# A change to a kernel

A Trainium2 kernel in Tile. Each change is traced through the code before it is run; then its result is given, and at the end why.

## The inputs

From the reference program:

~~~python
D_MODEL = 1024
BATCH = 1
SEQ = 256
DEPTH = 2
GRID_W = 64
CTX_LEN = 256
N_EVEN = (DEPTH + 1) // 2
N_ODD = DEPTH // 2
N_MOD = 6
EPS = 1e-6
FOURIER_HEADS = 4
FOURIER_HEAD_DIM = D_MODEL // 8
FOURIER_WIDTH = FOURIER_HEADS * FOURIER_HEAD_DIM
CONV_HEADS = 4
CONV_WIDTH = D_MODEL // 2
CONV_K = 3
EVEN_IN = FOURIER_WIDTH + 3 * CONV_WIDTH
EVEN_MIX = FOURIER_WIDTH + CONV_WIDTH
POOL_WINDOWS = (2, 4, 8, 16)
POOL_GROUPS = 4
POOL_GROUP_DIM = D_MODEL // 8
POOL_WIDTH = POOL_GROUPS * POOL_GROUP_DIM
HEAD_DIM = 64
N_Q_HEADS = (D_MODEL // 2) // HEAD_DIM
N_KV_HEADS = N_Q_HEADS // 4
Q_PER_KV = N_Q_HEADS // N_KV_HEADS
ATTN_WIDTH = N_Q_HEADS * HEAD_DIM
KV_WIDTH = N_KV_HEADS * HEAD_DIM
ODD_IN = POOL_WIDTH + ATTN_WIDTH + 2 * KV_WIDTH
ODD_MIX = POOL_WIDTH + ATTN_WIDTH
WINDOW = 128
BLOCK = 128
ROPE_THETA = 10000.0
N_EXPERTS = 16
N_GROUPS = 4
EXPERTS_PER_GROUP = N_EXPERTS // N_GROUPS
TOP_K = 2
D_EXPERT = D_MODEL // 2
_drawn_inputs = setup_inputs
def setup_inputs(seed: int = 0) -> dict:
    key = jax.random.key(seed)
    ks = jax.random.split(key, 24)
    f32 = jnp.float32
    nrm = lambda k, shape, s: jax.random.normal(k, shape, f32) * s
    D = D_MODEL
    return {
        "x": nrm(ks[0], (BATCH, SEQ, D), 1.0),
        "c": nrm(ks[1], (BATCH, D), 1.0),
        "ctx": nrm(ks[2], (BATCH, CTX_LEN, D), 1.0),
        "c_ctx": nrm(ks[3], (D,), 1.0),
        "ada_w": nrm(ks[4], (DEPTH, D, N_MOD * D), 0.5 * D ** -0.5),
        "ada_b": nrm(ks[5], (DEPTH, N_MOD * D), 0.02),
        "norm_mix_g": 1.0 + nrm(ks[6], (DEPTH, D), 0.02),
        "norm_ffn_g": 1.0 + nrm(ks[7], (DEPTH, D), 0.02),
        "even_w_in": nrm(ks[8], (N_EVEN, D, EVEN_IN), D ** -0.5),
        "even_conv_w": nrm(ks[9], (N_EVEN, CONV_K, CONV_WIDTH), CONV_K ** -0.5),
        "even_w_out": nrm(ks[10], (N_EVEN, EVEN_MIX, D), EVEN_MIX ** -0.5),
        "odd_w_in": nrm(ks[11], (N_ODD, D, ODD_IN), D ** -0.5),
        "odd_pool_w": nrm(ks[12], (N_ODD, POOL_GROUPS, POOL_GROUP_DIM, POOL_GROUP_DIM), POOL_GROUP_DIM ** -0.5),
        "odd_pool_scale": 1.0 + nrm(ks[13], (N_ODD, POOL_WIDTH), 0.02),
        "odd_sink": nrm(ks[14], (N_ODD, N_Q_HEADS), 0.5),
        "odd_w_out": nrm(ks[15], (N_ODD, ODD_MIX, D), ODD_MIX ** -0.5),
        "router_w": nrm(ks[16], (D, N_EXPERTS), D ** -0.5),
        "router_b": nrm(ks[17], (N_EXPERTS,), 0.01),
        "moe_w_gate": nrm(ks[18], (DEPTH, N_EXPERTS, D, D_EXPERT), D ** -0.5),
        "moe_w_up": nrm(ks[19], (DEPTH, N_EXPERTS, D, D_EXPERT), D ** -0.5),
        "moe_w_down": nrm(ks[20], (DEPTH, N_EXPERTS, D_EXPERT, D), D_EXPERT ** -0.5),
        "final_g": 1.0 + nrm(ks[21], (D,), 0.02),
    }
def setup_inputs(seed=0):
    import zlib
    import numpy as np
    out = dict(_drawn_inputs(seed))
    spreads = {}
    factors = {}
    for name, (base, spread) in spreads.items():
        noise = np.random.default_rng([zlib.crc32(name.encode()), seed]).standard_normal(out[name].shape)
        drawn = base * np.exp(spread * noise) if base else spread * noise
        out[name] = __import__('jax').numpy.asarray(drawn.astype(out[name].dtype))
    for name, factor in factors.items():
        out[name] = (out[name] * factor).astype(out[name].dtype)
    return out
~~~

## The kernel

This version passes the check below. Parts that the changes do not touch are left out, as marked.

~~~python
import math
from contextlib import ExitStack
import concourse.bass as bass
import concourse.tile as tile
from concourse import mybir
from concourse.bass import ds
from concourse._compat import with_exitstack
from concourse.masks import make_identity
F32 = mybir.dt.float32
F32R = mybir.dt.float32r
I32 = mybir.dt.int32
AF = mybir.ActivationFunctionType
OP = mybir.AluOpType
AX = mybir.AxisListType
D = 1024
KD = 8
# ... lines 17 to 21 left out
CAP = 128
# ... lines 23 to 26 left out
NPRE = 2
NPIECE = 5
NAHEAD = 4
NPOOL = 10
NPIN = 4
NTMP = 4
BH = 2
# ... lines 34 to 40 stand in the diff
    def _at(self, j, k):
        w = self.width
        n = 1024 // w
        t = self.pieces[k // n][j]
        return t[:, (k % n) * w:(k % n + 1) * w]
    def h(self, k):
        return self._at(0, k)
    def l(self, k):
        return self._at(1, k)
class Stream:
    def __init__(self, tc, ring, nring, npiece):
        self.tc, self.nc, self.ring = tc, tc.nc, ring
        self.nring, self.npiece = nring, npiece
        self.src, self.key, self.split = [], [], []
        self.tiles, self.parts = {}, {}
# ... lines 56 to 58 left out
        self.free = []
# ... lines 60 to 63 left out
        self.after = {}
        self.upto2 = 0
        self.upto = 1 << 30
    def add(self, key, parts, split):
        i = len(self.key)
        self.key.append(key)
        self.src.append(parts)
        self.split.append(split)
        if split:
# ... lines 73 to 89 left out
    def _release(self, i):
        self.tiles.pop(i)
        o = self.owner.pop(i)
        if o[1]:
            self.free.append(o)
        self.load()
    def _prep(self):
        while self.made < len(self.queue) and self.made - self.freed < self.npiece:
# ... lines 98 to 112 left out
            self.parts.setdefault(i, []).append((hi, lo))
# ... lines 114 to 116 left out
    def take(self, key, width=512):
        i = self.taken
        assert self.key[i] == key, (self.key[i], key)
        self.taken += 1
        if self.split[i]:
            self._prep()
            assert len(self.parts[i]) == 2, (key, self.made, self.freed)
            return Parts(self.parts[i], width)
        return self.tiles[i]
    def half(self):
        self.freed += 1
        self._prep()
    def done(self, i=None):
        i = self.taken - 1 if i is None else i
        if self.split[i]:
            self.parts.pop(i)
            self.freed += 1
            self._prep()
        else:
            self._release(i)
            self._prep()
@with_exitstack
def backbone(ctx: ExitStack, tc: tile.TileContext, I, out, dbg=None):
    nc = tc.nc
    dbg = dbg or {}
    V, S, G, T, Q = nc.vector, nc.scalar, nc.gpsimd, nc.tensor, nc.sync
    cp = ctx.enter_context(tc.tile_pool(name="cp", bufs=1))
    ring = ctx.enter_context(tc.tile_pool(name="ring", bufs=1))
    sm = ctx.enter_context(tc.tile_pool(name="sm", bufs=2))
    rs = ctx.enter_context(tc.tile_pool(name="rs", bufs=1))
    psum = ctx.enter_context(tc.tile_pool(name="psum", bufs=1, space=bass.MemoryType.PSUM))
    dram = ctx.enter_context(tc.tile_pool(name="dram", bufs=1, space=bass.MemoryType.DRAM))
    def phase(name):
        return tc.tile_pool(name=name, bufs=1, reuse_waits="tile")
    def mm_t():
        return psum.tile([128, 512], F32, name="mm", tag="mm", bufs=4)
    def y_t():
        return psum.tile([128, 512], F32, name="yp", tag="yp", bufs=2)
    def tr_t():
        return psum.tile([128, 512], F32, name="tr", tag="tr", bufs=2)
# ... lines 157 to 159 left out
    st = Stream(tc, ring, RING, NPIECE)
    def add_sq(key, w, r0, c0, split=True):
        st.add(key, [(lambda t: t, w[r0:r0 + 512, c0:c0 + 512].rearrange("(k p) f -> p k f", p=128))], split)
    def add_ada(l, i, half):
        for s in range(2):
            add_sq(("ada", l, i, half), I["ada_w"][l], s * 512, i * D + half * 512, False)
# ... lines 166 to 168 left out
    def add_quarter(l, i, q):
        v = I["ada_w"][l][:, i * D + q * 256:i * D + q * 256 + 256].rearrange("(k p) f -> p k f", p=128)
        st.add(("adaq", l, i, q), [(lambda t: t.rearrange("p a b -> p (a b)").rearrange("p (k f) -> p k f", f=256), v)],
               False)
    ewi, ewo = I["even_w_in"][0], I["even_w_out"][0]
    owi, owo = I["odd_w_in"][0], I["odd_w_out"][0]
    EV = (0, 1024, 1536, 512)
    def add_ei(b, s):
# ... lines 177 to 184 stand in the diff
        if q == 0:
            add_ei(1, 0)
            add_ei(0, 0)
    add_ei(0, 1)
    add_ei(1, 1)
    EO = [("ei", 2, 0), ("ei", 2, 1), ("ei", 3, 0), ("ei", 3, 1), ("eo", 0, 0), ("eo", 0, 1), ("eo", 1, 0), ("eo", 1, 1)]
    a_it = iter(ADA_EVEN)
    def some(it, n):
        return [next(it) for _ in range((1, 2, 1, 2, NEVEN > 6, NEVEN > 7, NEVEN > 8, NEVEN > 9)[n])]
    for n, (kind, b, s) in enumerate(EO):
        for p in some(a_it, n):
            add_ada(*p)
# ... lines 197 to 200 left out
    for p in ADA_ROUTE:
        add_ada(*p)
    SOLO = [plan.count("S") for plan in PLAN]
    UNITS = []
    for plan, n in zip(PLAN, SOLO):
        solo, pairs = iter(range(n)), iter(range(n, NE, 2))
        UNITS.append([(next(solo),) if x == "S" else (lambda p: (p, p + 1))(next(pairs)) for x in plan])
    ids = [cp.tile([1, NE], I32, name=f"ids{l}") for l in range(2)]
    which = {}
    def expert(l, p):
        if p < 2:
            return slice(p, p + 1)
# ... lines 213 to 233 left out
    for p in ADA_ODD[:NPRE]:
        add_ada(*p)
    add_cols(("oq",), owi, 512)
    st.add(("okv",), [(lambda t: t.rearrange("p a b -> p (a b)").rearrange("p (k f) -> p k f", f=256),
                       owi[:, 1024:1280].rearrange("(k p) f -> p k f", p=128))], True)
    add_cols(("op",), owi, 0)
    for p in ADA_ODD[NPRE:]:
        add_ada(*p)
    for half in range(2):
        add_sq(("oo", half), owo, 0, half * 512)
# ... lines 244 to 251 stand in the diff
    small = ExitStack()
    vp = small.enter_context(phase("vp"))
    vc = vp.tile([16, 128], F32, name="vc")
    S.dma_start(vc[0:8], I["c"].rearrange("b (k p) -> (b k) p", p=128))
    S.dma_start(vc[8:16], I["c_ctx"].rearrange("(k p) -> k p", p=128))
    H = [cp.tile([128, D], F32, name=f"H{c}", tag=f"H{c // 2}", bufs=2) for c in range(4)]
    def load_h(c):
        src = (I["x"], I["ctx"])[c // 2][0]
        Q.dma_start(H[c], src[(c % 2) * 128:(c % 2) * 128 + 128])
    load_h(0)
    load_h(1)
    csm = cp.tile([128, C_SEND], F32, name="csm")
    v1 = vp.tile([128, 128], F32, name="v1")
    for t, src in ((csm, I["k_small"]), (v1[0:96], I["ada_b"].rearrange("l (k p) -> (l k) p", p=128)),
# ... lines 266 to 273 left out
    rw = cp.tile([128, KD, NE], F32, name="rw")
# ... lines 275 to 279 left out
    sel2 = csm[:, C_SEL:C_SEL + 2]
    iop = csm[:, C_IOP:C_IOP + 1]
    idk = csm[:, C_IDT:C_IDT + 4]
    rk4 = csm[:, C_RK:C_RK + 4]
    thr = csm[:, C_THR:C_THR + 4]
    iop2 = csm[:, C_IO2:C_IO2 + 1]
# ... lines 286 to 291 stand in the diff
    V.memset(mhalf, -0.5)
    dum = cp.tile([128, 1], F32, name="dum")
    c1 = cp.tile([128, 128], F32, name="c1")
    c2 = cp.tile([128, 16], F32, name="c2")
    sT = cp.tile([128, KD, 32], F32, name="sT")
    V.memset(sT, 0.0)
    ps = tr_t()
    T.transpose(ps[:, 0:16], vc, idt[0:16, 0:16])
    for j in range(2):
        S.activation(sT[:, :, j], ps[:, 8 * j:8 * j + 8], AF.Silu)
    ps = tr_t()
    T.transpose(ps[:, 0:128], v1, idt)
    V.tensor_copy(c1, ps[:, 0:128])
    idr = cp.tile([128, 128], F32R, name="idr")
    V.tensor_copy(idr, idt)
    small.close()
# ... lines 308 to 310 left out
    def flush():
        while pend:
            pend.pop(0)()
    def ada(l, i, half):
        pa = y_t()
        for s in range(2):
            t = st.take(("ada", l, i, half))
            for j in range(4):
                T.matmul(pa[32 * j:32 * j + 32, :], sT[:, s * 4 + j, :], t[:, j, :],
                         start=(s == 0), stop=(s == 1), skip_group_check=True)
            st.done()
        finish(l, i, half * 4, 4, pa)
    def ada_quarter(l, i, q):
        pa = y_t()
        t = st.take(("adaq", l, i, q)).rearrange("p a b -> p (a b)").rearrange("p (k f) -> p k f", f=256)
        for k in range(KD):
# ... lines 327 to 329 left out
        st.done()
        finish(l, i, q * 2, 2, pa)
    def finish(l, i, k, n, pa):
        part = sm.tile([128, 512], F32, name="part", tag="part", bufs=2)
        S.activation(part[:, 0:n * 128], pa[:, 0:n * 128], AF.Copy)
        flush()
        def fin():
            pc = tr_t()
# ... lines 338 to 343 left out
            if i in (1, 4):
                gc = c1[:, 96 + 8 * l:104 + 8 * l] if i == 1 else c2[:, 8 * l:8 * l + 8]
                V.scalar_tensor_tensor(m, m, 1.0, gc[:, k:k + n, None].to_broadcast([128, n, 2]),
                                       op0=OP.add, op1=OP.mult)
        pend.append(fin)
    def rows(l, i0, i1, ns):
        n = (i1 - i0) * 8
        for s in range(ns):
            pt = tr_t()
            T.transpose(pt[0:n, 0:128], mcol[l][:, i0 * 8:i1 * 8, s], idt)
            rt = sm.tile([32, 128], F32, name="rowt", tag="rowt", bufs=1)
            S.copy(rt[0:n], pt[0:n, 0:128])
            Q.dma_start(mrow[l][s, i0 * 8:i1 * 8], rt[0:n])
    def spread(dst, l, i, s):
        Q.dma_start(dst, mrow[l][s, i * 8:i * 8 + 8].rearrange("k d -> (k d)").partition_broadcast(128))
# ... lines 359 to 362 left out
        S.activation(junk, h, AF.Square, scale=1.0 / 32, accum_out=ss)
# ... lines 364 to 368 left out
        G.tensor_tensor(r, r, mhalf, op=OP.pow)
        return r
    def mm3(o, lh, ll, rh, rl, first, last):
        T.matmul(o, lh, rh, start=first, stop=False)
        T.matmul(o, lh, rl, start=False, stop=False)
        T.matmul(o, ll, rh, start=False, stop=last)
    def split(hi, lo, x, eng):
        i = S.activation(hi, x, AF.Copy)
        eng.tensor_sub(lo, x, hi.bitcast(F32))
        return i
# ... lines 379 to 381 left out
    def route(nch, raw, r, bias):
# ... lines 383 to 388 left out
        st.after[S] = S.activation(aff, lg, AF.Sigmoid).ins
# ... lines 390 to 414 left out
        V.tensor_reduce(mx, gs, axis=AX.X, op=OP.max)
# ... lines 416 to 419 left out
        V.tensor_reduce(mx, og, axis=AX.X, op=OP.max)
# ... lines 421 to 424 left out
        comb = t3(16, "comb")
        V.tensor_mul(comb, oh, aff)
        ws = rs.tile([128, nch], F32, name="ws", tag="ws")
        V.tensor_reduce(ws, comb, axis=AX.X, op=OP.add)
# ... lines 429 to 431 left out
    def positions(nch, oh, n):
# ... lines 433 to 437 left out
        pm = rs.tile([128, nch, n], F32, name="posm", tag="posm")
# ... lines 439 to 452 left out
        for hf in range(2):
# ... lines 454 to 461 left out
    fd = dram.tile([512, D], F32, name="fd")
    with phase("even") as ep:
# ... lines 464 to 467 left out
        def t4k(name, tag, bufs=2):
            return ep.tile([128, D], F32, name=name, tag=tag, bufs=bufs)
        vf = ep.tile([16, 128], F32, name="vf")
        xsb = big("xs", "X").rearrange("p k f -> p (k f)")
        xs = [xsb[:, c * D:(c + 1) * D] for c in range(4)]
# ... lines 473 to 476 left out
        xT = big("xT", "XT")
# ... lines 478 to 537 left out
        st.npiece = 1
# ... lines 539 to 541 left out
        st.npiece = NPIECE
# ... lines 543 to 648 left out
        st.upto = st.key.index(("g", 0, 0)) - 1
# ... lines 650 to 652 left out
        def ffn_in(c):
            s = c // 2
            f = t4k("f", "z")
            for hf in range(2):
                hs = slice(hf * 512, hf * 512 + 512)
# ... lines 658 to 668 left out
        for half in range(2):
            banks = [mm_t() for _ in range(4)]
            hs = slice(half * 512, half * 512 + 512)
            for s in range(2):
# ... lines 673 to 679 left out
                for j in range(1 if s else 2):
                    for c in range(4):
                        cs = slice(c * 128, c * 128 + 128)
                        for k in (range(4) if s else (2 * j, 2 * j + 1)):
                            kk = s * 4 + k
                            mm3(banks[c], mTh[:, kk, cs], mTl[:, kk, cs], w.h(k), w.l(k), kk == 0, kk == 7)
                        if s == 1:
                            add_mod(t2k("am"), H[c][:, hs], banks[c], m2b[c // 2][:, hs], V if half else G)
                            if half:
                                r0.append(rstd_of(H[c], late[:, 0:1024]))
# ... lines 690 to 695 left out
                st.done()
        for c in range(4):
            dump(f"h_even_{c}", H[c])
        m = logits(3)
        ffn_in(2)
        st.npiece, st.limit = 0, st.key.index(("g", 0, 0)) + NAHEAD
        ffn_in(3)
        oh, og, comb = route(4, lg, r0, [lgb[:, c // 2] for c in range(4)])
        pm, pos_m = positions(4, oh, 16)
        dump("f0", fd)
        dump("comb0", comb)
    def mm_unit(o, l, n, name, xh, xl, s, first, last, between=()):
        u = UNITS[l][n]
        w = [st.take((name, l, p)) for p in u]
        i = st.taken - len(u)
        for k in range(4):
            kk = s * 4 + k
            if len(u) == 1:
                mm3(o, xh[:, kk], xl[:, kk], w[0].h(k), w[0].l(k), first and k == 0, last and k == 3)
            else:
                for h in range(2):
                    hs = slice(h * 64, h * 64 + 64)
                    T.matmul(o[hs], xh[:, kk, hs].bitcast(F32), w[h][:, k], start=first and k == 0, stop=last and k == 3,
# ... lines 719 to 721 left out
            if k == 3:
                for h in range(len(u)):
                    st.done(i + h)
# ... lines 725 to 727 left out
    def gu(name, l, n, xh, xl, at={}):
        pp = mm_t()
        def run(fs):
            return lambda: [f() for f in fs]
        for s in range(2):
            mm_unit(pp, l, n, name, xh, xl, s, s == 0, s == 1, [run(at.get(s * 2 + j, ())) for j in range(2)])
        return pp
    def down(pool, l, n, hh, hl, yh, yl):
        for half in range(2):
            pp = y_t()
            mm_unit(pp, l, n, "d", hh, hl, 0, True, True)
            hs = slice(half * 512, half * 512 + 512)
            split(yh[:, hs], yl[:, hs], pp, V)
    def order(l, pool, nch, oh):
        pk = tr_t()
        for c in range(nch):
            T.matmul(pk[0:16, 0:16], one[:, 0:16], oh[:, c], start=(c == 0), stop=(c == nch - 1))
        t16 = lambda n, name: pool.tile([16, n], F32, name=name, tag=name)
        key, kd, kc, place, over, cap = t16(16, "key"), t16(16, "kd"), t16(1, "kc"), t16(1, "place"), t16(1, "over"), t16(1, "cap")
        V.scalar_tensor_tensor(key, pk[0:16, 0:16], 32.0, kb[0:16], op0=OP.mult, op1=OP.add)
        V.tensor_mul(kd, key, idt[0:16, 0:16])
        V.tensor_reduce(kc, kd, axis=AX.X, op=OP.add)
# ... lines 750 to 755 stand in the diff
        V.tensor_scalar(perm, ior[0:16, 0:16], place, None, op0=OP.is_equal)
        pt = tr_t()
        T.matmul(pt[0:1, 0:16], eid[0:16], perm, start=True, stop=True)
        V.tensor_copy(ids[l], pt[0:1, 0:16])
        return perm, cap, over
    def arrange(l, pool, nch, perm, pm, comb, tag):
        n = nch * 128
        pmT = pool.tile([16, n], F32, name="pmT", tag=tag, bufs=2)
        pt = tr_t()
        for c in range(nch):
            T.transpose(pt[0:16, c * 128:(c + 1) * 128], pm[:, c], idt)
        V.tensor_copy(pmT, pt[0:16, 0:n])
        pt = tr_t()
# ... lines 769 to 772 left out
        pt = tr_t()
        for c in range(nch):
            T.transpose(pt[0:16, c * 128:(c + 1) * 128], comb[:, c], idt)
        cbT = pool.tile([16, n], F32, name="cbT", tag=tag, bufs=2)
        V.tensor_copy(cbT, pt[0:16, 0:n])
        pt = tr_t()
# ... lines 779 to 782 left out
        pt = tr_t()
# ... lines 784 to 787 left out
    def spread_ranks(u, rT, n):
        m = 128 // len(u)
        pb = tr_t()
        if len(u) == 1:
            T.matmul(pb[:, 0:n], idr[0:16, u[0]:u[0] + 1].to_broadcast([16, 128]), rT, start=True, stop=True)
        else:
            for h in range(2):
                T.matmul(pb[h * m:h * m + m, 0:n], idt[0:16, u[h]:u[h] + 1].to_broadcast([16, m]), rT.bitcast(F32),
                         start=True, stop=True, skip_group_check=True)
        return pb[:, 0:n], iop if len(u) == 1 else iop2
    def hidden(pool, pg, pu, w):
        sg = pool.tile([128, 512], F32, name="sg", tag="sg", bufs=2)
        S.activation(sg, pg, AF.Silu)
        V.scalar_tensor_tensor(sg, sg, w, pu, op0=OP.mult, op1=OP.mult)
        return sg
    def hid_T(pool, hid, pair):
        pt = tr_t()
        for q in range(4):
            T.transpose(pt[:, q * 128:(q + 1) * 128], hid[:, q * 128:(q + 1) * 128], idt)
# ... lines 807 to 810 left out
        hl = pool.tile([128, 4, 128], F32R, name="hl", tag="hl", bufs=1)
        p4 = pt.rearrange("p (k t) -> p k t", k=4)
        S.activation(hh, p4, AF.Copy)
        V.tensor_sub(hl, p4, hh.bitcast(F32))
        return hh, hl
    def overflow(l, pool, nch, pm, comb, cap, over, load_m5, m5, chunk, tag):
        pt = tr_t()
        T.transpose(pt[0:1, 0:16], over, idt[0:16, 0:16])
        m1 = pool.tile([1, 1], F32, name="ovs", tag="ovs")
        V.tensor_reduce(m1, pt[0:1, 0:16], axis=AX.X, op=OP.max)
        mi = pool.tile([1, 1], I32, name="ovi", tag="ovi")
        V.tensor_scalar(mi, m1, -float(CAP), 0.0, op0=OP.add, op1=OP.max)
        reg = nc.values_load(mi[0:1, 0:1], min_val=0, max_val=1024)
        def body():
# ... lines 825 to 827 left out
            V.tensor_scalar(ce, cap, float(CAP), None, op0=OP.add)
            pc = tr_t()
            T.matmul(pc[:, 0:16], ce.to_broadcast([16, 128]), idt[0:16, 0:16], start=True, stop=True)
            V.tensor_copy(cov[:, 0], pc[:, 0:16])
            for c in reversed(range(nch)):
# ... lines 833 to 841 stand in the diff
                        k = hf * 4 + q
                        T.transpose(pt[:, q * 128:(q + 1) * 128], f[:, k * 128:(k + 1) * 128], idt)
                    V.tensor_copy(fT[:, hf * 4:hf * 4 + 4].rearrange("p k t -> p (k t)"), pt)
                with tc.For_i(0, NE, 1) as e:
                    pg, pu = mm_t(), mm_t()
                    for k in range(KD):
                        for pp, wn, wt in ((pg, "moe_w_gate", "hh"), (pu, "moe_w_up", "hl")):
                            w = pool.tile([128, 512], F32, name="ov_w", tag=wt, bufs=1)
                            S.dma_start(w, I[wn][l, ds(e, 1), k * 128:(k + 1) * 128, :].rearrange("a p f -> (a p) f"))
                            T.matmul(pp, fT[:, k], w, start=(k == 0), stop=(k == KD - 1))
                    sg = pool.tile([128, 512], F32, name="ov_sg", tag="sg", bufs=2)
                    S.activation(sg, pg, AF.Silu)
                    V.tensor_mul(sg, sg, pu)
                    hT = pool.tile([128, 512], F32, name="ov_hT", tag="sg", bufs=2)
                    pt = tr_t()
                    for q in range(4):
                        T.transpose(pt[:, q * 128:(q + 1) * 128], sg[:, q * 128:(q + 1) * 128], idt)
                    V.tensor_copy(hT, pt)
                    py = [y_t(), y_t()]
                    for q in range(4):
                        for hf in range(2):
                            w = pool.tile([128, 512], F32, name="ov_wd", tag=("hh", "hl")[hf], bufs=1)
                            S.dma_start(w, I["moe_w_down"][l, ds(e, 1), q * 128:(q + 1) * 128,
                                                           hf * 512:(hf + 1) * 512].rearrange("a p f -> (a p) f"))
                            T.matmul(py[hf], hT[:, q * 128:(q + 1) * 128], w, start=(q == 0), stop=(q == 3))
                    for hf in range(2):
                        hs = slice(hf * 512, hf * 512 + 512)
                        t = pool.tile([128, 512], F32, name="ov_t", tag="amt", bufs=2)
                        V.scalar_tensor_tensor(t, py[hf], cov[:, c, ds(e, 1)], m5(c)[:, hs], op0=OP.mult, op1=OP.mult)
                        V.tensor_add(H[c][:, hs], H[c][:, hs], t)
        with tc.If(reg > 0):
            body()
    with phase("moe0") as mp:
        xT = {}
        def new_xT(n):
            pair = len(UNITS[0][n]) == 2
            xT[n] = tuple(None if pair and t == "xl" else mp.tile([128, KD, 128], F32R, name=t, tag=t, bufs=2)
                          for t in ("xh", "xl"))
        slw = mp.tile([128, 16], F32, name="slw")
        sli = mp.tile([128, 16], I32, name="sli")
        m5b = mp.tile([128, 2, D], F32, name="m5b")
        new_xT(0)
        xg = [mp.tile([128, D], F32, name=f"xg{j}") for j in range(2)]
        st.more(NTMP, lambda: mp.tile([128, 4, 512], F32, name="w", tag="y8", bufs=4), False)
        st.load()
        for t in xg:
            G.memset(t, 0.0)
        def id_weights(name, cw, n):
            t = mp.tile([128, 4, n, 4], F32R, name=name)
# ... lines 891 to 895 left out
        ranks, idw = pm, id_weights("idw2", comb, 2)
        units = UNITS[0]
        NU = len(units)
        def slots(n):
            u = units[n]
            w = 128 // len(u)
            se = mp.tile([128, 4, 128], F32R, name="se", tag="se", bufs=1)
            pp = tr_t()
            for h, p in enumerate(u):
                hs = slice(h * w, h * w + w)
                for c in range(4):
                    V.tensor_scalar(se[:, c, hs], ior[:, 0:w], ranks[:, c, p:p + 1], None, op0=OP.is_equal)
                for c in range(4):
                    T.matmul(pp[hs, 0:4], se[:, c, hs].bitcast(F32), idw[:, c, p].bitcast(F32), start=(c == 0), stop=(c == 3),
                             skip_group_check=True)
            V.tensor_scalar(sli[:, n:n + 1], pp[:, 0:1], OFF, None, op0=OP.add)
            return V.tensor_reduce(slw[:, n:n + 1], pp[:, 1:3], axis=AX.X, op=OP.add)
        def gather(e):
            return G.indirect_dma_start(out=xg[e % 2], out_offset=None, in_=fd,
                                 in_offset=bass.IndirectOffsetOnAxis(ap=sli[:, e:e + 1], axis=0),
                                 bounds_check=511, oob_is_err=False)
        def xpose(e, hf):
            if hf == 0 and e:
                new_xT(e)
            xh, xl = xT[e]
            pt = tr_t()
            for q in range(4):
                k = hf * 4 + q
                T.transpose(pt[:, q * 128:(q + 1) * 128], xg[e % 2][:, k * 128:(k + 1) * 128], idt)
            fs = slice(hf * 4, hf * 4 + 4)
            if xl is None:
                (V.tensor_copy if hf else S.copy)(xh[:, fs].bitcast(F32).rearrange("p k t -> p (k t)"), pt)
            else:
                split(xh[:, fs], xl[:, fs], pt.rearrange("p (k t) -> p k t", k=4), V)
        slots(0)
        gather(0)
        with tc.issue_after(m.ins):
            for p in ADA_ROUTE[:NA1]:
                ada(*p)
        with tc.issue_after(pos_m.ins):
            for p in ADA_ROUTE[NA1:]:
                ada(*p)
            flush()
        def spread_m5():
            for s in range(2):
# ... lines 941 to 947 stand in the diff
        st.after[G] = g1.ins
        st.upto2 = st.key.index(("g", 0, 0)) + NPIN
        for i in range(st.loaded, st.key.index(("g", 0, 0)) + NPOOL):
            st.behind[i] = g1
        st.load()
        spread_m5()
        warm(AF.Silu)
        xpose(0, 0)
        xpose(0, 1)
        ranks, combS, ranksT = arrange(0, mp, 4, perm, pm, comb, "amt")
        st.limit = st.key.index(("g", 1, UNITS[1][2][0]))
# ... lines 959 to 962 left out
        seT = {}
        def slotsT(n):
            pb, io = spread_ranks(units[n], ranksT, 512)
            if n not in seT:
                t = mp.tile([128, 2, 512], F32R, name="seT", tag="seT", bufs=2)
                i = n - (n + NU) % 2
                seT[i], seT[i + 1] = t[:, 0], t[:, 1]
            V.tensor_scalar(seT[n], pb, io, None, op0=OP.is_equal)
        ys = {}
        def down0(n, hh, hl):
            t = mp.tile([128, 2, D], F32R, name="y8", tag="y8", bufs=4)
            ys[n] = (t[:, 0], t[:, 1])
            down(mp, 0, n, hh, hl, *ys[n])
        def combine_unit(ns, c, half, late=False):
            hs = slice(half * 512, half * 512 + 512)
            pp = mm_t()
            i = 0
            for n in ns:
                for t in ys[n]:
                    T.matmul(pp, seT[n][:, c * 128:(c + 1) * 128], t[:, hs], start=(i == 0), stop=(i == 2 * len(ns) - 1))
                    i += 1
            am = mp.tile([128, 512], F32, name="am", tag="amt", bufs=2)
            if late:
                S.copy(am, pp)
                G.tensor_mul(am, am, m5b[:, c // 2, hs])
                G.tensor_add(H[c][:, hs], H[c][:, hs], am)
            else:
                add_mod(am, H[c][:, hs], pp, m5b[:, c // 2, hs], V if ns[-1] == NU - 1 else G)
        work = []
        def more(n):
            for _ in range(n):
                if work:
                    work.pop(0)()
        def combine(ns, cs=range(4)):
            for c in cs:
                for half in range(2):
                    work.append(lambda c=c, half=half: combine_unit(ns, c, half))
        hT = {}
        def hidT(n, hid):
            hT[n] = hid_T(mp, hid, len(units[n]) == 2)
        n4 = -(-(NU - 4) // 4)
        cuts = [(NU - 4) * j // n4 for j in range(n4 + 1)]
        pg = gu("g", 0, 0, *xT[0])
        for n in range(NU):
# ... lines 1007 to 1011 left out
            if n + 1 < NU:
                at[0].append(lambda: xpose(n + 1, 0))
                at[2].append(lambda: xpose(n + 1, 1))
            at[1].append(lambda: slotsT(n))
            if n + 3 < NU:
                at[3].append(lambda: (slots(n + 3), gather(n + 3)))
            pu = gu("u", 0, n, *xT.pop(n), at)
            hid = hidden(mp, pg, pu, slw[:, n:n + 1])
            if n == NU - 1:
                combine(range(NU - 4, NU - 1), (0, 1))
            if n + 1 < NU:
                at = {p: [lambda: more(1)] for p in range(4)}
                at[2].append(lambda: hidT(n, hid))
                pg = gu("g", 0, n + 1, *xT[n + 1], at)
            else:
                more(8)
                hidT(n, hid)
        st.npiece = NPIECE - 1
        down0(NU - 1, *hT.pop(NU - 1))
        combine([NU - 1], (0, 1))
        more(4)
        xo = {}
        def odd_x(c, x):
            r = rstd_of(H[c], x.bitcast(F32) if c < 2 else x, S)
            S.activation(x.bitcast(F32) if c < 2 else x, H[c], AF.Copy, scale=r)
            xo[c] = x
        for c in range(2):
            t = ("whi", "wlo")[c]
            odd_x(c, ring.tile([128, D], F32R, name=f"x{c}", tag=t, bufs=NPIECE))
        for c in (2, 3):
            for half in range(2):
# ... lines 1043 to 1051 stand in the diff
            return op.tile([128, 512], F32, name=name, tag="t2k", bufs=3)
        aA = [a4k(f"a{p}{c}", F32R) for c in range(2) for p in "hl"]
        xX = [t4k(f"x{c}") for c in (2, 3)] + [t4k("qr"), t4k("qT")]
        band = op.tile([128, 2, 4, 256], F32, name="band")
        aA += [a4k(f"a{p}{c}", F32R) for c in (2, 3) for p in "hl"]
        rope = op.tile([128, 2, 2, 64], F32, name="rope")
# ... lines 1058 to 1067 left out
        for p in ADA_ODD[:NPRE]:
            ada(*p)
        aT = []
        def odd_a(c):
            s = c // 2
            ah, al = (t.rearrange("p (k t) -> p k t", k=KD) for t in aA[2 * c:2 * c + 2])
            for hf in range(2):
                pt = tr_t()
                for q in range(4):
                    k = hf * 4 + q
                    T.transpose(pt[:, q * 128:(q + 1) * 128], xo[c].bitcast(F32)[:, k * 128:(k + 1) * 128], idt)
                a = t2k("aT").rearrange("p (k t) -> p k t", k=4)
                fs = slice(hf * 4, hf * 4 + 4)
                for q in range(4):
                    k = hf * 4 + q
                    V.tensor_scalar(a[:, q], pt[:, q * 128:(q + 1) * 128], mcol[1][:, 8 + k, s:s + 1],
                                    mcol[1][:, k, s:s + 1], op0=OP.mult, op1=OP.add)
                i = split(ah[:, fs], al[:, fs], a, G if c >= 2 and hf else V)
            aT.append((ah, al))
# ... lines 1087 to 1092 left out
        st.npiece = NPIECE
        small_loads()
        def rope_to(dst, pp, c, nh):
# ... lines 1096 to 1106 left out
            G.tensor_add(dst, t1[:, :n], t2[:, :n])
        def lat_block(key, between=()):
            banks = [mm_t(), mm_t()]
            for s in range(2):
                w = st.take(key)
                for k in range(4):
                    kk = s * 4 + k
                    for c in range(2):
                        mm3(banks[c], aT[c][0][:, kk], aT[c][1][:, kk], w.h(k), w.l(k), kk == 0, kk == 7)
                    if k == 1:
                        st.half()
                st.done()
# ... lines 1119 to 1149 left out
        pt = tr_t()
# ... lines 1151 to 1158 left out
        def pool_group(g):
            pp = tr_t()
# ... lines 1161 to 1164 left out
            def f():
                p2 = tr_t()
                T.matmul(p2[:, 0:256], pw[:, g], t, start=True, stop=True)
                V.tensor_scalar(t, p2[:, 0:256], c1[:, 124 + g:125 + g], None, op0=OP.mult)
                split(mT[0][0][:, g], mT[0][1][:, g], t, G)
# ... lines 1170 to 1172 left out
        def scores(b, c):
            mx = op.tile([128, 2], F32, name="mx", tag="mx", bufs=3)
            sps = []
            for v in range(2):
                sp = mm_t()
                hs = slice(v * 64, v * 64 + 64)
                T.matmul(sp, qT[hs, c, b * 128:(b + 1) * 128], kT[hs, :], start=True, stop=True)
                sps.append(sp)
            for v in range(2):
                ks = slice(128, 256) if b == 0 else slice(0, 128)
                V.tensor_add(sps[v][:, ks], sps[v][:, ks], mask[:, b])
                V.tensor_reduce(mx[:, v:v + 1], sps[v], axis=AX.X, op=OP.max)
            sk = snk[:, c:c + 5:4]
            nm = op.tile([128, 2], F32, name="nm", tag="nm", bufs=3)
            V.scalar_tensor_tensor(nm, mx, sc, sk, op0=OP.mult, op1=OP.max)
            V.tensor_scalar(nm, nm, -1.0, None, op0=OP.mult)
# ... lines 1189 to 1192 left out
            p = a4k("p").rearrange("p (v t) -> p v t", v=2)
# ... lines 1194 to 1197 left out
            for v in range(2):
                V.tensor_scalar(p[:, v], p[:, v], den[:, v:v + 1], None, op0=OP.mult)
            PN[b, c] = p
        ob = {}
        def attend(b, c):
            p = PN.pop((b, c))
            if c == 0:
                ob[b] = y_t()
            for v in range(2):
                pt = tr_t()
                for q in range(4):
                    T.transpose(pt[:, q * 128:(q + 1) * 128], p[:, v, q * 128:(q + 1) * 128], idt)
                pT = op.tile([128, 4, 128], F32, name="pTT", tag="pTT", bufs=2)
                (S.copy if v else V.tensor_copy)(pT.rearrange("p k t -> p (k t)"), pt)
                hs = slice(v * 64, v * 64 + 64)
                for q in range(4):
                    T.matmul(ob[b][hs, c * 128:(c + 1) * 128], vv[:, q, hs], pT[:, q], start=(q == 0), stop=(q == 3),
                             skip_group_check=True)
            if c == 3:
                bs = slice(b * 128, b * 128 + 128)
                split(mT[1][0][:, :, bs], mT[1][1][:, :, bs], ob[b].rearrange("p (c t) -> p c t", c=4), V)
        units = [(b, c) for b in range(2) for c in range(4)]
        scores(*units[0])
        ada_it = iter(ADA_ODD[NPRE:])
        for n, u in enumerate(units):
            if n + 1 < len(units):
                scores(*units[n + 1])
            if n < 4:
                f = pool_group(n)
# ... lines 1227 to 1237 stand in the diff
        spread(b3b, 1, 3, 0)
        rws, lgb = router_setup(1, op, 1)
        banks = [[mm_t() for _ in range(2)] for _ in range(2)]
        for j, key in enumerate(("oo", "ooa")):
            for half in range(2):
                hs = slice(half * 512, half * 512 + 512)
                w = st.take((key, half))
                for k in range(4):
                    for c in range(2):
                        cs = slice(c * 128, c * 128 + 128)
                        mm3(banks[half][c], mT[j][0][:, k, cs], mT[j][1][:, k, cs], w.h(k), w.l(k),
                            j == 0 and k == 0, j == 1 and k == 3)
                    if k == 1:
                        st.half()
                st.done()
# ... lines 1253 to 1259 stand in the diff
            dump(f"h_odd_{c}", H[c])
# ... lines 1261 to 1277 stand in the diff
        st.more(EXTRA, lambda: mp.tile([128, 4, 512], F32, name="w", tag="w", bufs=EXTRA))
        st.load()
        m5b = mp.tile([128, D], F32, name="m5b1")
        spread(m5b, 1, 5, 0)
        units = UNITS[1]
        NU = len(units)
        ranks, cw, ranksT = pm, comb, None
        xT, slw, sgT = {}, {}, {}
        def gather1(n):
            u = units[n]
            w = 128 // len(u)
            sg = mp.tile([128, 2, 128], F32R, name="sgm", tag="sgm", bufs=2)
            for c in range(2):
                for h, p in enumerate(u):
                    V.tensor_scalar(sg[:, c, h * w:h * w + w], ior[:, 0:w], ranks[:, c, p:p + 1], None, op0=OP.is_equal)
            xh = mp.tile([128, KD, 128], F32R, name="xh1", tag="xh", bufs=2)
            xl = mp.tile([128, KD, 128], F32R, name="xl1", tag="xl", bufs=2) if len(u) == 1 else None
            for hf in range(2):
                pt = tr_t()
                for q in range(4):
                    ks = slice((hf * 4 + q) * 128, (hf * 4 + q) * 128 + 128)
                    i = 0
                    for c in range(2):
                        for part in (fh[c][:, ks], fl[:, c, ks]):
                            T.matmul(pt[:, q * 128:(q + 1) * 128], part, sg[:, c], start=(i == 0), stop=(i == 3))
                            i += 1
                fs = slice(hf * 4, hf * 4 + 4)
                if xl is None:
                    (V.tensor_copy if hf else S.copy)(xh[:, fs].bitcast(F32).rearrange("p k t -> p (k t)"), pt)
                else:
                    split(xh[:, fs], xl[:, fs], pt.rearrange("p (k t) -> p k t", k=4), V)
            xT[n] = (xh, xl)
            pw_ = tr_t()
            p = u[0]
            for c in range(2):
                T.matmul(pw_[:, 0:2], sg[:, c].bitcast(F32), cw[:, c, p:p + 2], start=(c == 0), stop=(c == 1))
            t = mp.tile([128, 1], F32, name="slw1", tag="slw1", bufs=2)
            for h in range(len(u)):
                hs = slice(h * w, h * w + w)
                V.tensor_copy(t[hs], pw_[hs, h:h + 1])
            slw[n] = t
        def slotsT1(n):
            pb, io = spread_ranks(units[n], ranksT, 256)
            t = mp.tile([128, 256], F32R, name="sgT", tag="sgT", bufs=2)
            V.tensor_scalar(t, pb, io, None, op0=OP.is_equal)
# ... lines 1323 to 1329 stand in the diff
                for half in range(2):
                    hs = slice(half * 512, half * 512 + 512)
                    pp = mm_t()
                    for i, t in enumerate(ys[n]):
# ... lines 1334 to 1362 stand in the diff
            V.scalar_tensor_tensor(o, H[c], r, gfb, op0=OP.mult, op1=OP.mult)
            Q.dma_start(out[0, c * 128:(c + 1) * 128], o)
def constants():
    import numpy as np
    f = np.float32
# ... lines 1368 to 1372 left out
    small = np.zeros((128, C_SEND), f)
    for c in range(2):
        small[:, C_SEL + c] = p % 32 == c
    small[:, C_IOP] = p + 1
    for c in range(4):
        small[:, C_IDT + c] = p + 128 * c - OFF
    small[:, C_RK:C_RK + 4] = 4 - np.arange(4)
    small[:, C_THR:C_THR + 4] = 2 - np.arange(4)
# ... lines 1381 to 1386 stand in the diff
    mask = np.stack([np.where(p[None, :] <= p[:, None], 0, NEG), np.where(p[:, None] <= p[None, :], 0, NEG)], 1)
    n = np.arange(256)
    an = 2 * np.pi * (np.outer(n, n) % 256) / 256
    k_dft = np.stack([np.cos(an) / 16, -np.sin(an) / 16], 0).reshape(2, 2, 128, 256).transpose(2, 0, 1, 3)
    band = np.zeros((256, 4, 256))
# ... lines 1392 to 1405 left out
    out = {"k_cst": cst, "k_small": small, "k_dftd": dftd, "k_dft": k_dft, "k_mask": mask, "k_band": band,
# ... lines 1407 to 1412 left out
def kernel(**inputs):
# ... lines 1414 to 1426 left out
    for i, (shape, dtype) in enumerate(_OUTS):
        dt = _mybir.dt.from_np(_np.dtype(dtype))
        outs.append(nc.dram_tensor(f"out_{i}_dram", shape, dt, kind="ExternalOutput").ap())
# ... lines 1430 to 1433 left out
~~~

## The check

Each version is built for the chip and then run in the instruction-level simulator with its race detector on. The run must end, and the outputs must be finite and agree with the reference within bounds. A version can fail by a data race, a semaphore race, a deadlock, NaN or inf, wrong values, a read of memory that it has not written, or a refusal by the build. The simulator fills memory that was never written with NaN and refuses most reads of bytes that still belong to an earlier tile. Tile gives a tile its slot at its first write; tiles of one tag take their slots in the order in which the code first writes them, while other ready work may be reordered; a deadlock over slots is found when the kernel is built.

## Change 1, to the kernel above

~~~diff
--- before.py
+++ after.py
@@ -34,7 +34,7 @@
 NA1 = 2
 FSPLIT = ((0, 1), (0, 1), (0, 1), (0, 1))
 C_TRI, C_ONE, C_IOR, C_END = 0, 128, 256, 384
-C_SEL, C_IOP, C_IDT, C_RK, C_THR, C_IO2, C_EID, C_KBE, C_KB, C_SEND = 0, 2, 3, 7, 11, 15, 16, 17, 18, 34
+C_SEL, C_IOP, C_IDT, C_RK, C_THR, C_IO2, C_EID, C_KBE, C_KB, C_MC, C_SEND = 0, 2, 3, 7, 11, 15, 16, 17, 18, 34, 36
 class Parts:
     def __init__(self, pieces, width):
         self.pieces, self.width = pieces, width
@@ -177,8 +177,7 @@
         add_sq(("ei", b), ewi, s * 512, EV[b])
     ADA_EVEN = [(0, i, h) for i in (2, 3, 4, 5) for h in range(2)] + [(1, 1, 0), (1, 1, 1), (1, 0, 0)][:NEVEN - 8]
     ADA_ROUTE = [(1, 1, 0), (1, 1, 1), (1, 0, 0), (1, 0, 1)][NEVEN - 8:]
-    ADA_ODD = [(1, i, h) for i in (3, 4, 2) for h in range(2)]
-    ADA_ROUTE1 = [(1, 5, 0), (1, 5, 1)]
+    ADA_ODD = [(1, i, h) for i in (3, 4, 2, 5) for h in range(2)]
     for q in range(4):
         for i in (1, 0):
             add_quarter(0, i, q)
@@ -244,8 +243,6 @@
     for half in range(2):
         v = owo[512:1024, half * 512:half * 512 + 512].rearrange("(j c d) n -> j d c n", j=2, c=4)
         st.add(("ooa", half), [((lambda t, j=j: t[j * 64:(j + 1) * 64]), v[j]) for j in range(2)], True)
-    for p in ADA_ROUTE1:
-        add_ada(*p)
     add_moe(1)
     idt = cp.tile([128, 128], F32, name="idt")
     make_identity(nc, idt)
@@ -286,6 +283,7 @@
     eid = csm[:, C_EID:C_EID + 1]
     kbe = csm[:, C_KBE:C_KBE + 1]
     kb = csm[:, C_KB:C_KB + 16]
+    more_cap = csm[:, C_MC:C_MC + 2]
     epst = cp.tile([128, 1], F32, name="epst")
     V.memset(epst, EPS)
     mhalf = cp.tile([128, 1], F32, name="mhalf")
@@ -750,6 +748,7 @@
         V.tensor_scalar(kd, key, kc, None, op0=OP.is_ge)
         V.tensor_reduce(place, kd, axis=AX.X, op=OP.add)
         V.tensor_scalar(cap, place, SOLO[l] + 0.5, -CAP / 2, op0=OP.is_gt, op1=OP.mult)
+        V.tensor_add(cap, cap, more_cap[0:16, l:l + 1])
         V.tensor_scalar(over, kc, kbe[0:16], 1.0 / 32, op0=OP.subtract, op1=OP.mult)
         V.tensor_sub(over, over, cap)
         perm = t16(16, "perm")
@@ -833,9 +832,9 @@
                 V.tensor_tensor(cov[:, c], pm[:, c], cov[:, 0], op=OP.is_gt)
             V.tensor_mul(cov, cov, comb)
             for c in range(nch):
-                f = pool.tile([128, D], F32, name="ov_f", tag=tag, bufs=2)
+                f = pool.tile([128, D], F32, name="ov_f", tag=tag[0], bufs=2)
                 chunk(c, f)
-                fT = pool.tile([128, KD, 128], F32, name="ov_fT", tag=tag, bufs=2)
+                fT = pool.tile([128, KD, 128], F32, name="ov_fT", tag=tag[1], bufs=2)
                 for hf in range(2):
                     pt = tr_t()
                     for q in range(4):
@@ -941,7 +940,7 @@
                 spread(m5b[:, s], 0, 5, s)
         perm, cap, over = order(0, mp, 4, oh)
         overflow(0, mp, 4, pm, comb, cap, over, spread_m5, lambda c: m5b[:, c // 2],
-                 lambda c, t: S.dma_start(t, fd[c * 128:(c + 1) * 128]), "seT")
+                 lambda c, t: S.dma_start(t, fd[c * 128:(c + 1) * 128]), ("seT", "seT"))
         st.after[V] = slots(1).ins
         g1 = gather(1)
         st.npiece, st.limit, st.upto = NPIECE, st.key.index(("g", 0, UNITS[0][2][0])), 1 << 30
@@ -1043,9 +1042,10 @@
                 combine_unit(range(NU - 4, NU), c, half, True)
     fp = ctx.enter_context(phase("fp"))
     fl = fp.tile([128, 2 * D + 32], F32R, name="fl")[:, 0:2 * D].rearrange("p (c f) -> p c f", c=2)
+    def x_t(name, dt=F32):
+        return fp.tile([128, D], dt, name=name, tag="X", bufs=4)
     with phase("odd") as op:
-        def t4k(name):
-            return op.tile([128, D], F32, name=name, tag="X", bufs=4)
+        t4k = x_t
         def a4k(name, dt=F32):
             return op.tile([128, D], dt, name=name, tag="A", bufs=8)
         def t2k(name):
@@ -1227,11 +1227,11 @@
             attend(*u)
             if n < 4:
                 f()
-            if n < 6 - NPRE:
+            if n < 8 - NPRE:
                 ada(*next(ada_it))
             if n == 6:
                 flush()
-                rows(1, 2, 5, 1)
+                rows(1, 2, 6, 1)
         m2b, s4b, b3b = a4k("m2b"), t4k("s4b"), t4k("b3b")
         spread(m2b, 1, 2, 0)
         spread(s4b, 1, 4, 0)
@@ -1253,7 +1253,7 @@
                 if j:
                     for c in range(2):
                         add_mod(t2k("am"), H[c][:, hs], banks[half][c], m2b[:, hs], V if half else G)
-        fh = []
+        fh, fT = [], []
         lg = y_t()
         r1 = []
         for c in range(2):
@@ -1261,17 +1261,21 @@
             r = rstd_of(H[c], a4k("junk"))
             r1.append(r)
             raw_logits(H[c], a4k("hT").rearrange("p (k t) -> p k t", k=KD), lg[:, c * 16:c * 16 + 16], rws[:, 0])
-            f = t4k("f")
+            f = a4k("f")
             V.scalar_tensor_tensor(f, H[c], r, s4b, op0=OP.mult, op1=OP.mult)
             V.tensor_add(f, f, b3b)
             dump(f"f1_{c}", f)
             fh.append(cp.tile([128, D], F32R, name=f"fh{c}", tag="H1", bufs=2))
             split(fh[c], fl[:, c], f, G)
+            fT.append(tuple(x_t(f"f{p}{c}", F32R).rearrange("p (k t) -> p k t", k=KD) for p in "hl"))
+            for hf in range(2):
+                pt = tr_t()
+                for q in range(4):
+                    k = hf * 4 + q
+                    T.transpose(pt[:, q * 128:(q + 1) * 128], f[:, k * 128:(k + 1) * 128], idt)
+                fs = slice(hf * 4, hf * 4 + 4)
+                split(fT[c][0][:, fs], fT[c][1][:, fs], pt.rearrange("p (k t) -> p k t", k=4), V)
         oh, og, comb = route(2, lg, r1, [lgb[:, 0]] * 2)
-        for p in ADA_ROUTE1:
-            ada(*p)
-        flush()
-        rows(1, 5, 6, 1)
         pm, pos_m = positions(2, oh, 16)
         dump("comb1", comb)
     with phase("moe1") as mp:
@@ -1323,7 +1327,7 @@
             sgT[n] = t
         ys = {}
         def down1(n, hh, hl):
-            ys[n] = [mp.tile([128, D], F32R, name=f"{t}1", tag=t, bufs=2) for t in ("yh", "yl")]
+            ys[n] = [x_t(f"{t}1", F32R) for t in ("yh", "yl")]
             down(mp, 1, n, hh, hl, *ys[n])
         def combine1(n):
             for c in range(2):
@@ -1334,29 +1338,61 @@
                         T.matmul(pp, sgT[n][:, c * 128:(c + 1) * 128], t[:, hs], start=(i == 0), stop=(i == 1))
                     am = mp.tile([128, 512], F32, name="am", tag="amt", bufs=2)
                     add_mod(am, H[c][:, hs], pp, m5b[:, hs], V if n == NU - 1 else G)
+        def dense(os, name, xs, s, first, last):
+            w = st.take((name, 1, 0))
+            for k in range(4):
+                for o, (xh, xl) in zip(os, xs):
+                    mm3(o, xh[:, s * 4 + k], xl[:, s * 4 + k], w.h(k), w.l(k), first and k == 0, last and k == 3)
+                if k == 1:
+                    st.half()
+            st.done()
+        pgs, pus = ([mm_t(), mm_t()] for _ in range(2))
+        for s in range(2):
+            dense(pgs, "g", fT, s, s == 0, s == 1)
         perm, cap, over = order(1, mp, 2, oh)
-        overflow(1, mp, 2, pm, comb, cap, over, lambda: spread(m5b, 1, 5, 0), lambda c: m5b,
-                 lambda c, t: V.tensor_add(t, fh[c].bitcast(F32), fl[:, c].bitcast(F32)), "yh")
         st.limit = 1 << 30
         st.load()
-        gather1(0)
+        for s in range(2):
+            dense(pus, "u", fT, s, s == 0, s == 1)
+        gather1(1)
         ranks, cw, ranksT = arrange(1, mp, 2, perm, pm, comb, "amt")
-        pg = gu("g", 1, 0, *xT[0])
-        for n in range(NU):
-            if n:
+        hTs = []
+        for c in range(2):
+            sg = mp.tile([128, 512], F32, name="sg", tag="sg", bufs=2)
+            S.activation(sg, pgs[c], AF.Silu)
+            V.tensor_mul(sg, sg, pus[c])
+            pt = tr_t()
+            for q in range(4):
+                T.transpose(pt[:, q * 128:(q + 1) * 128], sg[:, q * 128:(q + 1) * 128], idt)
+            t = x_t("hid", F32R).rearrange("p (j k t) -> p j k t", j=2, k=4)
+            split(t[:, 0], t[:, 1], pt.rearrange("p (k t) -> p k t", k=4), V)
+            hTs.append((t[:, 0], t[:, 1]))
+        pg = gu("g", 1, 1, *xT[1])
+        for half in range(2):
+            hs = slice(half * 512, half * 512 + 512)
+            pys = [y_t(), y_t()]
+            dense(pys, "d", hTs, 0, True, True)
+            for c in range(2):
+                am = mp.tile([128, 512], F32, name="am", tag="amt", bufs=2)
+                V.scalar_tensor_tensor(am, pys[c], comb[:, c, 0:1], m5b[:, hs], op0=OP.mult, op1=OP.mult)
+                G.tensor_add(H[c][:, hs], H[c][:, hs], am)
+        for n in range(1, NU):
+            if n > 1:
                 down1(n - 1, *hid_T(mp, hid, len(units[n - 1]) == 2))
             pu = gu("u", 1, n, *xT[n])
             hid = hidden(mp, pg, pu, slw[n])
             slotsT1(n)
-            if n:
+            if n > 1:
                 combine1(n - 1)
             if n + 1 < NU:
                 gather1(n + 1)
                 pg = gu("g", 1, n + 1, *xT[n + 1])
         down1(NU - 1, *hid_T(mp, hid, len(units[-1]) == 2))
-        gfb = mp.tile([128, D], F32, name="gfb", tag="yl", bufs=2)
+        gfb = mp.tile([128, D], F32, name="gfb", tag="xl", bufs=2)
         Q.dma_start(gfb, I["final_g"].partition_broadcast(128))
         combine1(NU - 1)
+        overflow(1, mp, 2, pm, comb, cap, over, lambda: None, lambda c: m5b,
+                 lambda c, t: V.tensor_add(t, fh[c].bitcast(F32), fl[:, c].bitcast(F32)), ("xh", "xl"))
         for c in range(2):
             o = mp.tile([128, D], F32, name="o", tag="xh", bufs=2)
             r = rstd_of(H[c], o)
@@ -1381,6 +1417,7 @@
     small[:, C_IO2] = p % 64 + 1
     small[:, C_EID] = p
     small[:, C_KB:C_KB + 16] = np.where(np.arange(16) < 2, 2.0 ** (17 - np.arange(16)), -np.arange(16))
+    small[0, C_MC + 1] = CAP
     small[:16, C_KBE] = small[0, C_KB:C_KB + 16]
     ang = 2 * np.pi * (np.outer(p, p) % 128) / 128
     dftd = np.concatenate([np.cos(ang), np.sin(ang)], 1) / math.sqrt(128)
~~~

### Trace

1. Hunks in order.
- Constants: `C_MC` at 34, `C_SEND` becomes 36; `csm` and `k_small` widen by two columns.
- `ADA_ODD` gains i=5; `ADA_ROUTE1` and its stream entries go.
- `more_cap` is a view of `csm`; `order` adds it to `cap`.
- `overflow` takes two tags, and moe0 passes `("seT", "seT")`.
- Tag "X" (4 × 4 KiB) moves from `op` to `fp`.
- In the attention loop, `ada` runs for n<6 and `rows(1, 2, 6, 1)` is called.
- `f` moves to tag "A"; `fT` is transposed into four X tiles; the late `ada` calls are dropped.
- moe1: `ys` use X; `dense` handles expert 0; gathering starts at unit 1; `overflow` moves to the end; `gfb` goes to tag "xl".

2. Who writes `more_cap`? `small` is zeros of width `C_SEND`, and `small[0, C_MC + 1] = CAP` sets one value. `csm` is `[128, C_SEND]`, loaded from `k_small`. `V.tensor_add(cap, cap, more_cap[0:16, l:l+1])` has two [16,1] SBUF inputs, both starting at partition 0, so neither the quadrant hang nor a shape error arises. For l=0 the column is zero. For l=1 only partition 0, expert 0, gets 128.

3. Does expert 0 then need the fallback? `over` is count − cap = count − 128, and `overflow` subtracts CAP again. With 256 tokens the result is at most 0. In the body `ce` is 256 for expert 0, and its position cannot exceed 256, so `cov` is zero there. The other experts keep their earlier values.

4. Stream order, by hand. Old takes: g0 ×2, u0 ×2, g1 ×2, d0 ×2, u1 and on. New takes: `dense(pgs,"g")` for s=0,1; `dense(pus,"u")` for s=0,1; `gu("g",1,1)` twice; `dense(...,"d")` twice; then n=1 takes u1. The order is identical, and key `(name, 1, 0)` is what `mm_unit` built for the solo unit (0,). The new ADA entries follow `(1,2,1)` in `ADA_ODD[NPRE:]`, and the loop takes six of them before "oo". `take` asserts the key, and it agrees. `add_moe` is left out, but its order is fixed by the passing takes.

5. Pieces: width 512 gives n=2, so k=0,1 read piece 0 and k=2,3 piece 1. `dense` calls `half()` after every k==1 matmul for both chunks and `done()` after k==3. Each frees its piece only after its last reader. Expert 0's weights lie before `st.limit`, the index of `("g", 1, UNITS[1][2][0])`, so `dense` g can run before `order` has produced `ids[1]`; the limit is raised only after `order`.

6. `ada` and `rows`. `ADA_ODD` has 8 entries; two are taken early, six in the loop at n=0 to 5. The last `fin` is pending, and at n==6 `flush()` runs it before `rows(1, 2, 6, 1)`. That call has n=32: `rowt` is [32,128] and `pt[0:32]` fits. `mrow` rows 16:48 are thus written before `spread(m5b, 1, 5, 0)` in moe1.

7. PSUM tag "yp" has two slots. Does `ada` at n=4,5 deadlock with `ob[1]` held? At n=4, `attend` creates `ob[1]`, then `ada` takes the other slot; `finish` copies `pa` out at once, and n=5 reuses it. Nothing in that release waits on `ob[1]`. The slot goes to whichever tile is free, as ob[0] with the tiles at n=0 to 3 shows by count: five tiles, one of them held throughout.

8. X slots: x2, x3, qr, qT, U, s4b, b3b, then fh0, fl0, fh1, fl1. The first pair follows the readers of two older tiles; `s4b` and `b3b` are still live then, giving four. The second pair needs `s4b` and `b3b`, whose last reads are c=1's `scalar_tensor_tensor` and `tensor_add`, both earlier in code. Then hid0 and hid1 need two fT tiles free; all fT reads end in `dense(pus...)`, which is earlier. ys[1] uses the other two. ys[2] follows `dense` d, the last reader of hid. In each later trip ys[n-1] is consumed by `combine1(n-1)` before the next pair. No cycle.

9. Tag "A" (8): per chunk junk, hT, f. `f` is read by `split` and eight transposes in the same trip, so nothing outlives it. Its move out of X makes room for fT.

10. PSUM "mm" (4): pgs and pus fill all four. Between them and their readers, does anything else ask for mm? `order`, `gather1(1)` and `arrange` show `tr_t` only in printed lines. `gu("g",1,1)` comes after both Silu and `tensor_mul` reads. Good.

11. Numbers. `dense` g contracts 8 blocks with start at s=0,k=0 and stop at s=1,k=3. Each output is one whole 2 KiB bank, so groups interleaved over two tiles do not clear each other's written-bits: the Trainium skill's PSUM page limits that clearing to the bank of the output. `hid` [128,1024] splits as j=2,k=4,t=128; `hTs[c][0][:, k]` contracts the 512 expert columns. The weight `comb[:, c, 0:1]` is expert 0's column, zero for tokens not routed there, finite and unpermuted. `scalar_tensor_tensor` has one PSUM tensor, `pys[c]`, which the PSUM page allows; the GpSimd add uses only SBUF.

12. `gather1(1)` runs before `arrange`, with `ranks, cw = pm, comb`. Is rank 1 expert 1? kb is 2^17 and 2^16 for experts 0,1, against at most 32·256 plus a small negative for others; expert 0 is at least 131072 and expert 1 at most 65536+8192. Places are 1 and 2, and `expert` already treats p<2 as static. `comb` column 1 is therefore right.

13. `overflow` late. `pm` and `comb` (printed `posm` in `rs`) have no later allocation; `fh`, `fl` remain. `m5b` was spread at the start, so `lambda: None` leaves valid data. Tag "xl": `gfb` holds one slot until the final loop, and ov_fT for c=0 and c=1 pass through the other in turn; c=0's readers precede c=1's write. "xh" has ov_f, then `o`. Each is 4 KiB. The body's H adds precede the final `rstd_of` in code, tracked by Tile.

14. Space: X moves 16 KiB from `op` to `fp`; moe1 loses yh and yl, also 16 KiB. Both phases net to zero. Late tags in an outer pool also occur with `rs` inside "even".

15. Loop bounds: n=1 skips `down1` and `combine1`, n=2 uses `hid` of 1, and the tail handles NU−1. `slw[1]` and `xT[1]` come from `gather1(1)`; index 0 is never read.

16. Weighing: no fault followed from the printed lines. The riskiest new access is `gfb` in "xl" held across the conditional body's ov_fT tiles; it closes because ov_fT of c=0 has all its readers before that of c=1. Second is fT[1] taking the slots of `s4b` and `b3b`, closed by the earlier `V.tensor_add(f, f, b3b)`. The forecast is a pass, with the remaining doubt on the left-out loader lines.

Verdict before the run: it passes the check (chance of passing: 80 in 100).

### Result

The version deadlocked.

~~~text
DeadlockException: Deadlock detected!
Tile ov_fT_8685 (needed by I-8673, BassTileConditionalBlock from kernel.py::871) is waiting for a slot of tag 'xl' of pool 'moe1' (bufs=2); only 1 of that tag's slots is held (by gfb_8627), but this control-flow block can't start until as many are free as its body uses.
If the tiles on a line above must be live at the same time, raise bufs= for their tag or give some of them another tag.
  line 1467, in kernel: with _tile.TileContext(nc, schedule_with_timeline_sim=True) as tc:
~~~

## Trying a fix

The message says that the conditional block cannot start: its tile `ov_fT` needs tag "xl" of pool `moe1`, `bufs=2`, of which `gfb` holds one slot. `body()` names `ov_fT` with `tag[1]` once for each of `nch` = 2 chunks, so it uses both slots, and the block needs both free at its start. Steps 13 and 16 let the two tiles pass in turn through one slot. `gfb` is written before `overflow` and last read by the final loop's `scalar_tensor_tensor` into `o`, which needs `H[c]` after the block: a cycle. The change set it off by putting `gfb` on "xl" ahead of the moved `overflow`. A repair that leaves the body on tag "xl" with `bufs=2` has to keep both slots free until the block ends. Writing `gfb` after `overflow` does so without more space. `o`, on "xh", already follows the block; moe0's "seT" call precedes the `seT` tiles.

~~~diff
--- before.py
+++ after.py
@@ -1389,9 +1389,9 @@
                 pg = gu("g", 1, n + 1, *xT[n + 1])
         down1(NU - 1, *hid_T(mp, hid, len(units[-1]) == 2))
-        gfb = mp.tile([128, D], F32, name="gfb", tag="xl", bufs=2)
-        Q.dma_start(gfb, I["final_g"].partition_broadcast(128))
         combine1(NU - 1)
         overflow(1, mp, 2, pm, comb, cap, over, lambda: None, lambda c: m5b,
                  lambda c, t: V.tensor_add(t, fh[c].bitcast(F32), fl[:, c].bitcast(F32)), ("xh", "xl"))
+        gfb = mp.tile([128, D], F32, name="gfb", tag="xl", bufs=2)
+        Q.dma_start(gfb, I["final_g"].partition_broadcast(128))
         for c in range(2):
             o = mp.tile([128, D], F32, name="o", tag="xh", bufs=2)
~~~

At the block, "xl" has only gathered tiles whose readers come earlier, so both slots can come free; `gfb` then takes one that `ov_fT` has left, and its readers follow. No tile, tag or byte is added. The body's other tags hold only tiles whose readers precede the block in code. What remains is a second fault behind the build, in values or in the left-out lines; a pass is the likelier outcome. Chance of passing: 83 in 100.

The patched version passed the check.

The run bears out that writing `gfb` after `overflow` removes the deadlock; the patched version was not run on a chip. The patch cures the fault and keeps what the change set out to do. It gives up issuing the `final_g` load ahead of the block. Another place, untested, would be to keep `gfb` early but on tag "X", where `combine1(NU - 2)` has already read its two tiles and the body uses none.

## Why change 1 failed

The rule comes from the message: a conditional block starts only when every tag has as many slots free as the tiles that the whole body first writes use, so a tile that the body does not use and that is released only after the block counts against it from the start. The kernel before the change was protected twice: its `overflow` ran before `gfb` was written, and it used "yh" while `gfb` used "yl".

On a chip. The build stops while the instructions are being ordered, so no program exists and nothing reaches a chip.

The trace in hindsight. Step 13 reached the right lines, and it is true that `gfb` holds one slot until the final loop, but it closed them falsely: "ov_fT for c=0 and c=1 pass through the other in turn". That assumed that a conditional body claims slots one tile at a time, as straight-line code does, and step 16 repeated it as the closing reason. Tile schedules the block as one unit, so the slots have to be counted for the body as a whole.

Step 7 words one point wrongly, "The slot goes to whichever tile is free": it is the slot that is free, and the tiles of a tag are first written in the order of the code. Its count of the two slots of "yp" holds. The stream order, the value of `over` and the 16 KiB balance of steps 4, 3 and 14 recount correctly. The patched version passed with these lines as they were.

To carry over. When a change moves a Tile conditional block, changes its tags or puts another tile on one of them, count for each tag the slots that the tiles first written in the whole body use against those free at the block's start, and treat a tile first written before the block and read after it by an instruction that needs what the block writes, as `gfb` is, as held throughout.
